# A change to a kernel

A Trainium2 kernel in raw Bass. Each change is traced through the code before it is run; then its result is given, and at the end why.

## The inputs

From the reference program:

~~~python
D_MODEL = 1024
BATCH = 1
SEQ = 256
DEPTH = 2
GRID_W = 64
CTX_LEN = 256
N_MIXERS = 2
N_HEADS = 16
N_KV_HEADS = 4
HEAD_DIM = D_MODEL // N_HEADS
GROUP = N_HEADS // N_KV_HEADS
Q_DIM = N_HEADS * HEAD_DIM
KV_DIM = N_KV_HEADS * HEAD_DIM
WINDOW = 128
BLOCK = 128
ROPE_THETA = 10000.0
ROPE_QUARTER = HEAD_DIM // 4
CONV_WIDTH = 3
D_FF = 2816
N_MOD = 9
RMS_EPS = 1e-6
NEG_INF = -1e30
HALF_STEP = 0.5
DEPTH_2 = 1
HEAD_DIM_2 = 64
ROPE_DIM = HEAD_DIM_2 // 4
ROPE_THETA_2 = 500000.0
NORM_EPS = 1e-6
ATTN_SCALE = HEAD_DIM_2 ** -0.5
NSA_HEADS = 8
NSA_GROUPS = 2
NSA_REP = NSA_HEADS // NSA_GROUPS
CMP_LEN = 32
CMP_STRIDE = 16
CMP_HIDDEN = 256
SEL_BLOCK = 64
SEL_TOPN = 8
WINDOW_2 = 512
WIN_QBLOCK = 128
NSA_QCHUNK = 64
MOBA_HEADS = 8
MOBA_BLOCK = 256
MOBA_TOPK = 3
MOBA_QCHUNK = 16
PAD_MULT = 256
D_FF_2 = ((-(-8 * D_MODEL // 3)) + 255) // 256 * 256
PLE_DIM = 256
IN_COLS = sum(IN_SPLITS)
IN_CUTS = tuple(int(c) for c in np.cumsum(IN_SPLITS)[:-1])
def setup_inputs(seed=0):
    out = dict(first_inputs(seed))
    for name, value in second_inputs(seed + 1).items():
        if name != "x":
            out[name + "_2"] = value
    return out
def setup_inputs(seed=0):
    import zlib
    import numpy as np
    out = dict(_drawn_inputs(seed))
    spreads = {}
    factors = {'attn_sink': 8.0,
     'nsa_q_gain_2': 7.18,
     'nsa_kc_gain_2': 8.0,
     'nsa_ks_gain_2': 8.0,
     'nsa_kw_gain_2': 8.0,
     'nsa_pe_k_2': 8.0,
     'nsa_pe_v_2': 3.951,
     'moba_q_gain_2': 7.178,
     'moba_k_gain_2': 8.0,
     'g_ple_2': 3.98}
    for name, (base, spread) in spreads.items():
        noise = np.random.default_rng([zlib.crc32(name.encode()), seed]).standard_normal(out[name].shape)
        drawn = base * np.exp(spread * noise) if base else spread * noise
        out[name] = __import__('jax').numpy.asarray(drawn.astype(out[name].dtype))
    for name, factor in factors.items():
        out[name] = (out[name] * factor).astype(out[name].dtype)
    return out
~~~

## The kernel

This version passes the check below. Parts that the changes do not touch are left out, as marked.

~~~python
from collections import namedtuple
from contextlib import ExitStack
import concourse.bass as bass
from concourse import mybir
F32 = mybir.dt.float32
F32R = mybir.dt.float32r
I32 = mybir.dt.int32
ALU = mybir.AluOpType
ACT = mybir.ActivationFunctionType
P = 128
D = 1024
NC = D // P
S = 256
# ... lines 14 to 19 left out
HD = 64
EPS = 1e-6
UNIT = 2048
# ... lines 23 to 27 left out
PARTS = ((0, 0), (0, 1), (1, 0))
# ... lines 29 to 31 left out
X, Z = 0, 1
COLS = (slice(0, S), slice(S, T2))
# ... lines 34 to 37 left out
    units, first = [], {}
    def phase(name, ul, elems, src=None, at=0, cols=COLS[X]):
        first[name] = len(units)
# ... lines 41 to 81 left out
UNITS, FIRST = weight_units()
COUNT = {name: sum(u.phase == name for u in UNITS) for name in FIRST}
def phase_units(*names):
    return [u for name in names for u in range(FIRST[name], FIRST[name] + COUNT[name])]
# ... lines 86 to 88 left out
for name, n, part in (("gu0a", 2, slice(None)), ("dn0a", 1, slice(None)), ("gu0b", 2, slice(0, 11)),
                      ("dn0bx", 1, slice(0, 6, 2)), ("conv_b", 2, slice(None)), ("conv_outx", 1, slice(0, 2)),
                      ("gu1a", 2, slice(None)), ("dn1a", 1, slice(None)), ("gu1b", 2, slice(0, 11)),
                      ("dn1bx", 1, slice(0, 6, 2)),
                      ("gu2a", 2, slice(None)), ("dn2a", 1, slice(None)), ("gu2b", 2, slice(0, 11)),
                      ("dn2bx", 1, slice(0, 6, 2))):
# ... lines 95 to 106 left out
HI_STARTS, LO_STARTS = (0, 80), (48, 0)
# ... lines 108 to 111 left out
def grows(u):
    return UNITS[u].elems > UNITS[u - 2].elems or UNITS[u - 2].phase == "ple_proj"
def moves_up(u):
    return any(weight_at(u, starts) > weight_at(u - 2, starts) for starts in (HI_STARTS, LO_STARTS))
def sum_out(o):
    return 2 * o + 1
def sum_in(i):
    return 2 * i if i < 7 else i + 6
def build(nc, t, out, vec_at):
# ... lines 121 to 128 left out
    mats = sb("mats", [P, 4, P])
    swap2 = sb("swap2", [P, P])
    ident, mean, head_ones, swap1 = (mats[:, j, :] for j in range(4))
    w_raw = [sb(f"w_raw{j}", [P, UNIT]) for j in range(2)]
    w_hi = [sb(f"w_hi{j}", [P, UNIT + (80, 96)[j]], F32R) for j in range(2)]
    w_lo = [sb(f"w_lo{j}", [P, UNIT + 80], F32R) for j in range(2)]
    sb("fill0", [P, 32])
    x = sb("x", [P, NC, T2])
    gate_tmp = sb("gate_tmp", [P, 2, T2])
    prod = sb("prod", [P, 2, T2])
    sq = sb("sq", [P, 2, T2])
    ssum = sb("ssum", [P, 2, T2])
    tok = sb("tok", [P, 9])
    stats = sb("stats", [P, 5, 64])
# ... lines 143 to 146 left out
    ab = sb("ab", [P, 2, NC, 2])
    ps_g = mem.enter_context(nc.psum_tensor("ps_g", [P, 4, 512], F32))
    ps_s = mem.enter_context(nc.psum_tensor("ps_s", [P, 4, 512], F32))
    ring = [gate_tmp[:, 0, :], gate_tmp[:, 1, :], prod[:, 0, :], prod[:, 1, :]]
    pair_slots = [gate_tmp, prod]
    b1 = ExitStack()
    h1 = [sb(f"h{j}", [P, NC, T2], F32R, b1) for j in range(2)]
# ... lines 154 to 159 left out
    apart = ExitStack()
# ... lines 161 to 169 left out
    h2 = [sb(f"b2_h{j}", [P, NC, S], F32R, b2) for j in range(2)]
# ... lines 171 to 193 left out
    def hi_of(u):
        at = weight_at(u, HI_STARTS)
        return w_hi[u % 2][:, at:at + UNIT]
    def lo_of(u):
        at = weight_at(u, LO_STARTS)
        return w_lo[u % 2][:, at:at + UNIT]
# ... lines 200 to 217 left out
    roots = ssum[:, 1, 0:S]
    two_roots = ssum[:, 1:2, 0:S].to_broadcast([P, 2, S])
    UNROOTED = {5: h1, 6: h2, 7: h3, 8: h2}
    SHIFTED = slice(0, S + 2)
    shift_cols = slice(S, S + 2)
    def unrooted_scale(i, c):
        return ab[:, 0, c, 0:1] if i == 5 else vec(IN2[i], c)
    p_in = x[:, 0:2, S:T2]
    proj = [ps_s[:, 1, :], ps_s[:, 2, :], ps_s[:, 3, :], ps_g[:, 1, :]]
    def own_bank(u):
        return ps_g[:, 3 - u % 2, :].rearrange("p (m n) -> p m n", m=2)
    def rotated(rr):
        return ps_s[:, 2 + rr % 2, :].rearrange("p (a n) -> p a n", a=2)
    def mean_of(s):
        return ps_s[:, s, S:T2]
    def vec(name, j=0, n=1):
        a = vec_at[name] + j
        return vecs[:, a:a + n]
    def mod_at(layer, k):
        a = (layer * N_MOD + k) * NC
        return mod_sb[:, a:a + NC, :]
# ... lines 239 to 245 left out
            return x[:, jp, S:T2]
        return mod_raw[(jp - 8) // 4][:, S * (jp % 4):S * (jp % 4) + S]
# ... lines 248 to 260 stand in the diff
    def last_squares(r, s):
        return slot(3, s) if r % 2 == 0 else pair_of(sq, s)
    def pair_of(a, s):
        return a[:, s, :].rearrange("p (a n) -> p a n", a=2)
# ... lines 265 to 352 left out
    hi_made, lo_made = sem("hi_made"), sem("lo_made")
    half_done, unit_done, evac = sem("half_done"), sem("unit_done"), sem("evac")
# ... lines 355 to 361 left out
    sq_made, sq_added, sums_done, std_made, root_made = (
        [sem(f"{n}_{s}") for s in "xz"] for n in ("sq_made", "sq_added", "sums_done", "std_made", "root_made"))
    tok_turned, tok_kept = sem("tok_turned"), sem("tok_kept")
    ab_made = sem("ab_made")
    n_mult, n_shift, n_high, n_low, o_scaled, o_mult, o_added = (
        [sem(f"{n}_{s}") for s in "xz"]
        for n in ("n_mult", "n_shift", "n_high", "n_low", "o_scaled", "o_mult", "o_added"))
# ... lines 369 to 377 left out
    gates_made, rooted, shift_kept, prod_made = (
        sem(n) for n in ("gates_made", "rooted", "shift_kept", "prod_made"))
    shift_hi, shift_lo = sem("shift_hi"), sem("shift_lo")
# ... lines 381 to 421 left out
    def tensor_program():
        def first_mods():
            pe.wait_ge(cond_made, 1)
            for n in range(4):
                pe.wait_ge(first_in[n], 16)
                for k in range(NC):
                    g = 32 * (k % 4)
                    mm = pe.matmul(ps_g[g:g + 32, n % 2, :], cond[:, k, :], w_first[n][:, :, k, :],
# ... lines 430 to 434 left out
                for m in range(4):
                    mm = pe.matmul(ps_g[:, 2 + n % 2, 2 * m:2 * m + 2], first_rows[n % 2][:, m * P:(m + 1) * P],
                                   vec("add_groups", 0, 2), start=True, stop=True)
                mm.then_inc(first_turned, 1)
        def sums(r, s):
# ... lines 440 to 467 stand in the diff
                        if beside is not None:
                            beside((half * mt + m) * kc // 2 + k - half * kc // 2)
# ... lines 470 to 476 stand in the diff
                mm.then_inc(half_done if half == 0 else unit_done, 1)
        def token_unit(u, acts, beside=None):
            w = [w_.rearrange("p (k n) -> p k n", k=NC) for w_ in (hi_of(u), lo_of(u))]
            pe.wait_ge(lo_made, 2 * u + 2)
            pe.wait_ge(evac, u - 1)
            for i in range(UNITS[u].cols.start // P, UNITS[u].cols.stop // P):
                for k in range(NC):
                    if beside is not None:
                        beside(i * NC + k)
                    for n, (wp, ap) in enumerate(PARTS):
                        mm = pe.matmul(ps_g[:, 2 * (u % 2) + i // 2, S * (i % 2):S * (i % 2) + S],
# ... lines 488 to 492 left out
        def feature_phase(name, acts, kc, mt, ready=None, beside=None):
            for n, u in enumerate(phase_units(name)):
                feature_unit(u, acts, kc, mt, ready if n == 0 else None,
                             None if beside is None else lambda at, n=n: beside(n, at))
        def root_at(i, sums_i):
            def beside(n, at):
                if (n, at) == sums_i:
                    sums(sum_in(i), X)
            return beside
# ... lines 502 to 509 left out
        def ffn(f, i, h, hid):
# ... lines 511 to 515 left out
            elif f < 3:
                feature_phase(f"gu{f}ax", h, NC, 2, normed(i, X),
                              norms_at(Z, i - 1, i, "gux"))
# ... lines 519 to 526 stand in the diff
            by_tile = lambda k: pe.wait_ge(half_lo, halves_by(k, f"gu{f}b"))
            if f < 3:
# ... lines 529 to 648 left out
        BANKS = (2, 3, 0)
# ... lines 650 to 673 left out
        def compress_second():
# ... lines 675 to 679 left out
            for g in range(2):
                for m in range(2):
                    mm = pe.matmul(ps_s[0:15, 1, S + g * HD:S + (g + 1) * HD], hid_c[:, 1, m, g * 15:g * 15 + 15],
                                   vec("cw2_v", m * HD, HD), start=(m == 0), stop=(m == 1))
            mm.then_inc(c_second, 1)
        def kc_sum():
            pe.wait_ge(kc_squared, 1)
            pe.matmul(ps_s[:, 1, KC], head_ones, kc_tmp, start=True, stop=True).then_inc(kc_summed, 1)
        def kc_swap():
# ... lines 689 to 698 stand in the diff
            sum_rows(range(4))
            feature_unit(a[5], h2, NC, 2)
# ... lines 701 to 749 left out
        def ple():
# ... lines 751 to 754 left out
            for pair in range(NC // 2):
                for m in (2 * pair, 2 * pair + 1):
                    for k in range(2):
                        for n, (wp, ap) in enumerate(PARTS):
                            mm = pe.matmul(proj[pair][:, S * (m % 2):S * (m % 2) + S], w[wp][:, k, m * P:(m + 1) * P],
# ... lines 760 to 763 left out
            root = root_at(8, (0, 2))
            for u in phase_units("ple_gate"):
                feature_unit(u, h2, NC, 2, normed(8, X) if UNITS[u].ul == 0 else None,
                             lambda at, n=UNITS[u].ul: root(n, at), one_bank=True)
        sums(sum_in(0), X)
        first_mods()
        ffn(0, 0, h1, hid1)
        conv()
# ... lines 772 to 780 stand in the diff
        ffn(4, 7, h3, hid2)
        ple()
    def vector_program():
# ... lines 784 to 811 left out
        def low_half(u, n):
            if u < len(UNITS):
                half = UNITS[u].elems // 2
                cols = slice(n * half, (n + 1) * half)
                dve.wait_ge(hi_made, 2 * u + n + 1)
                dve.tensor_tensor(lo_of(u)[:, cols], w_raw[u % 2][:, cols], hi_of(u)[:, cols].bitcast(F32),
                                  ALU.subtract).then_inc(lo_made, 1)
# ... lines 819 to 821 left out
        def low_ahead(u):
            low_half(u + 3, 0)
        def low_put_off(u):
            if grows(u + 2):
                low_ahead(u - 1)
            low_half(u + 2, 1)
            low_ahead(u)
# ... lines 829 to 833 left out
            product(mod_raw[g % 2][:], g, X, dump).then_inc(mod_step, 1)
        def mod_product_z(g):
# ... lines 836 to 842 stand in the diff
            needed = 2 * ((layer * N_MOD + k + 1) * NC - N_FIRST)
            if needed > 0:
                dve.wait_ge(mod_step, needed)
        def scale_out(o):
            layer, k, n, weight = OUT[o]
            mods_there(layer, k)
# ... lines 849 to 863 stand in the diff
            dve.scalar_tensor_tensor(ab[:, 0], mod_at(layer, k + 1), 1.0, g_at(layer, n),
                                     ALU.add, ALU.mult).then_inc(ab_made, 1)
        def scale_in(i):
            layer, k, n = IN[i]
            mods_there(layer, k + 1)
            dve.scalar_tensor_tensor(ab[:, 0], mod_at(layer, k + 1), 1.0, g_at(layer, n),
                                     ALU.add, ALU.mult).then_inc(ab_made, 1)
# ... lines 871 to 881 left out
        def out_pairs(o, s, pairs):
            for n in range(0, len(pairs), 2):
                out_mults(o, s, pairs[n:n + 2])
                out_adds(o, s, pairs[n:n + 2])
        def in_mult(i, s, p):
            if p == 0:
                dve.wait_ge(root_made[s], sum_in(i) + 1)
            if p >= 2:
                dve.wait_ge(n_low[s], 4 * i + p - 1)
            dve.tensor_tensor(slot(p, s), x[:, 2 * p:2 * p + 2, COLS[s]], spread_of(s),
                              ALU.mult).then_inc(n_mult[s], 1)
        def in_low(i, s, h, p):
            two = slice(2 * p, 2 * p + 2)
            dve.wait_ge(n_high[s], 4 * i + p + 1)
            dve.tensor_tensor(h[1][:, two, COLS[s]], slot(p, s), h[0][:, two, COLS[s]].bitcast(F32),
# ... lines 897 to 907 stand in the diff
        def beside(code, o, i, s, h):
            for word in code.split():
# ... lines 910 to 921 left out
        def turn_of(u, hid=None, keep_off=False, ahead=None):
            ph, ul = UNITS[u].phase, UNITS[u].ul
            cs = UNITS[u].cols
            s = stream_of(u)
            j = u % 2
            if ph[:3] in ("gu3", "gu4"):
                dve.wait_ge(unit_done, u + 1)
# ... lines 929 to 938 stand in the diff
                    dve.scalar_tensor_tensor(prod[:, j, cs], prod[:, j, cs], stats[:, j, 1:2], gate_tmp[:, j, cs],
                                             ALU.add, ALU.mult).then_inc(prod_made, 1)
                else:
                    dve.tensor_tensor(prod[:, j, cs], prod[:, j, cs], gate_tmp[:, j, cs], ALU.mult).then_inc(prod_made, 1)
# ... lines 943 to 959 left out
            elif ph == "dn4a" or ph[:2] == "dn" and ph[3] == "b":
# ... lines 961 to 964 left out
                dve.tensor_tensor(d, d, ps_g[:, 2 * j, cs], ALU.add).then_inc(evac, 1)
            elif ph == "w_out":
                d = x[:, 2 * ul:2 * ul + 2, 0:S]
                dve.wait_ge(unit_done, u + 1)
                dve.tensor_tensor(d, d, ps_g[:, 2 * j:2 * j + 2, 0:S], ALU.add).then_inc(evac, 1)
            elif ph in ("w_in_a", "w_in_d") or ph == "w_in_b" and ul == 0:
                dst = {"w_in_a": qk, "w_in_b": qk[:, 16:18, :], "w_in_d": gates}[ph]
                dve.wait_ge(unit_done, u + 1)
# ... lines 973 to 979 stand in the diff
            if ph == "dn4b" and ul % 2:
                unrooted_low(8, ul // 2)
            if ahead is not None:
# ... lines 983 to 1010 left out
            if ph in SCALES_IN and ul == 1:
                scale_out(SCALES_IN[ph])
                scale_in(SCALES_IN[ph] + 1)
        SCALES_IN = {"dn0bx": 0, "conv_outx": 1, "dn1bx": 2, "dn2bx": 3}
# ... lines 1015 to 1021 stand in the diff
        def window(us, codes, o, i, s, hid=None):
# ... lines 1023 to 1096 left out
        def attn_layer():
# ... lines 1098 to 1114 left out
            dve.wait_ge(evac, kz + 1)
            dve.tensor_copy(k1[:, :, S:T2], k_raw[:, :, S:T2]).then_inc(rot_made, 1)
            dve.tensor_scalar(vec("neg_sink", 0, 16), vec("sink", 0, 16), -1.0, None, ALU.mult).then_inc(neg_made, 1)
            turn_of(kz)
            low_ahead(kz)
            dve.wait_ge(neg_made, 1)
# ... lines 1121 to 1127 stand in the diff
            ins.then_inc(angle_step, 1)
            dve.wait_ge(angle_step, steps[0])
        pos_f, turns_f, kf, ang = (sq[:, 0, 0:S], sq[:, 0, S:T2], sq[:, 1, 0:S], sq[:, 1, S:T2])
# ... lines 1131 to 1154 left out
        BANKS = (2, 3, 0)
# ... lines 1156 to 1162 left out
        def rotate2(pairs, n0):
            for n, pair in enumerate(pairs):
# ... lines 1165 to 1167 left out
                dve.tensor_tensor(ring[pair % 4].rearrange("p (a n) -> p a n", a=2),
                                  ps_s[:, BANKS[n0 + n], :].rearrange("p (a n) -> p a n", a=2),
                                  rope2[:, 1:2, :].to_broadcast([P, 2, S]), ALU.mult).then_inc(r_sin, 1)
            for n, pair in enumerate(pairs):
                two = qk[:, 2 * pair:2 * pair + 2, :]
                dve.wait_ge(r_cos, pair + 1)
                dve.wait_ge(r_sin, pair + 1)
# ... lines 1175 to 1181 stand in the diff
            dve.wait_ge(gn_hi, 1)
            dve.tensor_tensor(gn[1], gate_n[:], gn[0].bitcast(F32), ALU.subtract).then_inc(gn_lo, 1)
# ... lines 1184 to 1269 left out
        def ple():
# ... lines 1271 to 1274 left out
            for u in phase_units("ple_gate"):
# ... lines 1276 to 1283 left out
                dve.tensor_tensor(x[:, two, 0:S], x[:, two, 0:S], yt[:, two, :], ALU.add).then_inc(pair_added, 1)
                low_half(u + 2, 1)
                low_ahead(u)
        def split_p():
            dve.wait_ge(p_hi, 1)
            dve.tensor_tensor(p_r[1][:], p_in, p_r[0][:].bitcast(F32), ALU.subtract).then_inc(p_lo, 1)
        def last_of(name):
# ... lines 1291 to 1297 stand in the diff
        dve.wait_ge(x_in, 16)
        first_norm()
# ... lines 1300 to 1314 left out
        window(phase_units("dn1bz"), BESIDE_DVE["dnz"], 2, 3, X)
        window(phase_units("gu2ax"), BESIDE_DVE["gux"], 2, 3, Z, hid1)
# ... lines 1317 to 1340 stand in the diff
        up_phase()
        turns(phase_units("w_out"), last_off=True)
        low_put_off(last_of("w_out"))
        keep_roots(7)
        split_p()
        ffn_units(4, hid2, last_off=True)
        ple()
    def scalar_program():
        def high_half(u, n):
            if u < len(UNITS):
                half = UNITS[u].elems // 2
                cols = slice(n * half, (n + 1) * half)
                if n == 0:
                    act.wait_ge(raw_in[u % 2], 16 * (u // 2 + 1))
                if u >= 2:
                    act.wait_ge(unit_done if n or grows(u) or moves_up(u) else half_done, u - 1)
                act.activation(hi_of(u)[:, cols], w_raw[u % 2][:, cols], ACT.Copy).then_inc(hi_made, 1)
# ... lines 1358 to 1360 left out
        def high_ahead(u):
            high_half(u + 3, 0)
        def high_put_off(u):
            if grows(u + 2):
                high_ahead(u - 1)
            high_half(u + 2, 1)
            high_ahead(u)
        def squares(r, s, p, src):
            if p == 0 and r:
                act.wait_ge(sums_done[s], r)
            into = pair_of(ssum if p == 0 else sq, s)
            if p == 3 and r in LAST_APART[s] and r % 2 == 0:
                into = last_squares(r, s)
            elif p >= 2:
                act.wait_ge(sq_added[s], added_ahead(r, s) + p - 1)
            act.activation(into, src[:, 2 * p:2 * p + 2, COLS[s]], ACT.Square).then_inc(sq_made[s], 1)
        def first_mods():
# ... lines 1378 to 1387 left out
            for n in range(4):
# ... lines 1389 to 1391 left out
                act.activation(first_rows[n % 2], ps_g[:, n % 2, :], ACT.Copy).then_inc(copied_by_pe, 1)
            high_half(0, 0)
            for p in range(4):
                if p == 2:
                    high_half(0, 1)
# ... lines 1397 to 1403 stand in the diff
            if p == 0:
                act.wait_ge(ab_made, 2 * o + 2)
            if p >= 2:
                act.wait_ge(o_added[s], 4 * o + p - 1)
            for a in range(2):
                ins = act.activation(slot(p, s)[:, a, :], y[:, 2 * p + a, COLS[s]], ACT.Copy,
                                     scale=ab[:, 1, 2 * p + a, s:s + 1])
            ins.then_inc(o_scaled[s], 1)
# ... lines 1412 to 1414 left out
        def taken_in(i, s, h, p):
# ... lines 1416 to 1418 left out
            if i < 6:
                layer, k, n = IN[i]
                act.wait_ge(ab_made, 2 * i + 1)
                for a in range(2):
                    c = 2 * p + a
                    ins = act.activation(slot(p, s)[:, a, :], slot(p, s)[:, a, :], ACT.Identity,
                                         bias=mod_at(layer, k)[:, c, s:s + 1], scale=ab[:, 0, c, s:s + 1])
                ins.then_inc(n_shift[s], 1)
                act.wait_ge(n_shift[s], 4 * i + p + 1)
# ... lines 1428 to 1435 stand in the diff
                    sqrt_ready()
                elif word == "R":
                    root(sum_out(o), s)
                elif word == "V":
                    root(sum_in(i), s)
                elif word[0] == "s":
                    scaled(o, s, int(word[1]))
                elif word[0] == "q":
# ... lines 1444 to 1471 stand in the diff
            s = stream_of(u)
            j = u % 2
            if ph[:3] == "gu3":
                act.wait_ge(rooted, ROOTED[u] + 1)
                act.activation(gate_tmp[:, j, cs], gate_tmp[:, j, cs], ACT.Silu,
                               bias=stats[:, j, 0:1]).then_inc(gate_made, 1)
# ... lines 1478 to 1480 left out
            elif ph[:2] == "gu" or ph[:7] == "conv_cu":
                act.wait_ge(unit_done, u + 1)
                if u >= 2:
                    act.wait_ge(evac, u - 1)
                act.activation(gate_tmp[:, j, cs], ps_g[:, 2 * j, cs],
                               ACT.Silu if ph[:2] == "gu" else ACT.Copy).then_inc(gate_made, 1)
            elif ph[:2] == "dn" and ph[3] == "a" and ph != "dn4a":
                act.wait_ge(unit_done, u + 1)
# ... lines 1489 to 1494 stand in the diff
                act.wait_ge(unit_done, u + 1)
                if ul == 0:
                    act.activation(k_raw[:, :, cs], ps_g[:, 2 * j:2 * j + 2, cs], ACT.Copy).then_inc(evac, 1)
                else:
                    act.activation(v_tok1[:, 2 * s:2 * s + 2, :], ps_g[:, 2 * j + s, :].rearrange("p (a n) -> p a n", a=2),
                                   ACT.Copy).then_inc(evac, 1)
# ... lines 1501 to 1535 left out
            elif ph[:7] == "conv_cu":
                act.wait_ge(evac, u + 1)
                act.activation(y[:, ul, cs], wide[:, j, s, 1:S + 1], ACT.Copy,
                               scale=vec("conv_w", NC + ul)).then_inc(conv_mid, 1)
            elif ph == "conv_b":
                act.wait_ge(evac, u + 1)
                act.activation(hid[0][:, 2 * ul:2 * ul + 2, :], prod[:], ACT.Copy).then_inc(half_hi, 1)
# ... lines 1543 to 1556 stand in the diff
            for u, code in zip(us, codes, strict=True):
                before, evacuated, turned = (code or "||").split("|")
                beside(before, o, i, s, h1)
# ... lines 1560 to 1599 left out
        def attn_layer():
# ... lines 1601 to 1606 left out
            high_ahead(kz)
            turn_of(vz, keep_off=True)
# ... lines 1609 to 1615 stand in the diff
                (pos_i[:], t["positions"].partition_broadcast(P)),
                (to_row[:], t["to_row"]),
# ... lines 1618 to 1632 left out
        def row_squares(pairs):
            for pair in pairs:
                act.wait_ge(evac, FIRST["w_in_a"] + pair + 1)
                if pair >= 4:
                    act.wait_ge(r_summed, 1)
# ... lines 1638 to 1646 stand in the diff
            load_tables(3, 5)
            high_ahead(a[1])
# ... lines 1649 to 1651 left out
            act.activation(gn[0], gate_n[:], ACT.Copy).then_inc(gn_hi, 1)
# ... lines 1653 to 1709 left out
        def sigmoids(ul):
            for tiles in (slice(2 * ul, 2 * ul + 2), slice(NC + 2 * ul, NC + 2 * ul + 2)):
                ins = act.activation(gates[:, tiles, :], gates[:, tiles, :], ACT.Sigmoid)
            ins.then_inc(gates_made, 1)
        def up_phase():
            for u in phase_units("w_up"):
# ... lines 1716 to 1720 left out
                act.activation(h2[0][:, 2 * ul:2 * ul + 2, :], merged, ACT.Copy).then_inc(merge_hi, 1)
                high_ahead(u)
        def last_of(name):
# ... lines 1724 to 1730 stand in the diff
        for p in range(4):
            squares(sum_in(0), Z, p, x)
# ... lines 1733 to 1745 left out
        window(phase_units("dn1bz"), BESIDE_ACT["dnz"], 2, 3, X)
        window(phase_units("gu2ax"), BESIDE_ACT["gux"], 2, 3, Z, hid1)
# ... lines 1748 to 1759 stand in the diff
        act.wait_ge(evac, D_UNITS[-1] + 1)
        sigmoids(0)
# ... lines 1762 to 1769 left out
        ffn_units(4, hid2, last_off=True)
# ... lines 1771 to 1773 left out
    def pool_program():
# ... lines 1775 to 1781 left out
        def adds(r, s):
            for p in range(1, 4):
                add(r, s, p)
# ... lines 1785 to 1795 left out
        def cosines(pairs):
            for pair in pairs:
                two = qk[:, 2 * pair:2 * pair + 2, :]
                pool.wait_ge(r_swapped, pair + 1)
                pool.tensor_tensor(two, two, rope2[:, 0:1, :].to_broadcast([P, 2, S]), ALU.mult).then_inc(r_cos, 1)
        adds(sum_in(0), X)
        adds(sum_in(0), Z)
        for o, given, taken in ((0, "dnz", "cux"), (1, "outz", "gux"), (2, "dnz", "gux"), (3, "dnz", "kvq")):
            adds(sum_out(o), X)
            window(BESIDE_ACT[given], o, X, 1 if given == "outz" else 2)
# ... lines 1806 to 1812 stand in the diff
        adds(sum_in(7), X)
        adds(sum_in(8), X)
# ... lines 1815 to 1838 left out
    t, cols, vec_at = {}, [], {}
# ... lines 1840 to 1851 left out
    two = lambda a: np.tile(a, 2)
# ... lines 1853 to 1881 left out
        for half in range(2):
# ... lines 1883 to 1940 left out
    gu, dn = i["w_ffn_in_2"][0], i["w_ffn_out_2"][0]
# ... lines 1942 to 1958 left out
~~~

## The check

Each version is built for the chip and then run in the instruction-level simulator with its race detector on. The run must end, and the outputs must be finite and agree with the reference within bounds. A version can fail by a data race, a semaphore race, a deadlock, NaN or inf, wrong values, a read of memory that it has not written, or a refusal by the build. The simulator fills memory that was never written with NaN and refuses most reads of bytes that still belong to an earlier tile.

## Change 1, to the kernel above

~~~diff
--- before.py
+++ after.py
@@ -248,13 +248,34 @@
     IN = [(0, 0, 0), (0, 3, 2), (0, 6, 4), (1, 0, 0), (1, 3, 2), (1, 6, 4)]
     IN2 = {6: "g_mix", 7: "g_ffn", 8: "g_ple"}
     OUT = [(0, 2, 1, 0.5), (0, 5, 3, 1.0), (0, 8, 5, 0.5), (1, 2, 1, 0.5), (1, 5, 3, 1.0), (1, 8, 5, 0.5)]
+    def chunk_of(i, c):
+        return 4 * 5 + NC * (i - 5) + c
     def stream_of(u):
         return Z if UNITS[u].cols == COLS[Z] else X
     def slot(p, s):
         return pair_slots[p % 2][:, :, COLS[s]]
+    def bare_slot(p):
+        return pair_slots[p % 2][:, :, COLS[p // 2]]
+    def tile_of(u, m):
+        ph, ul = UNITS[u].phase, UNITS[u].ul
+        if ph == "gu3a" and ul == 2:
+            return ps_s[:, 2 + m, :]
+        return ps_g[:, 2 * (u % 2) + m, :]
+    def quarter_of(u):
+        bank = (2 * (FIRST["w_in_a"] % 2) + UNITS[u].ul) % 4
+        return ps_g[:, bank, :].rearrange("p (m n) -> p m n", m=2)
+    def mean_for(r, s):
+        return mean_of(Z) if s == X and r in (sum_in(5), sum_in(6)) else mean_of(s)
+    def square_place(p):
+        return pair_of((ssum, sq)[p % 2], p // 2)
+    SPLIT_BEFORE = (FIRST["gu3a"], FIRST["w_in_a"])
+    def in_quarter(u):
+        return UNITS[u].phase == "w_in_a" and UNITS[u].ul < 4
     LAST_APART = ({sum_in(i) for i in range(5)} | {sum_out(4), sum_out(5)},
                   {sum_in(i) for i in range(5)} | {sum_out(o) for o in range(4)})
     def adds_of(r, s):
+        if s == X and r in (sum_in(5), sum_in(6)):
+            return 0
         return 2 if r in LAST_APART[s] else 3
     def added_ahead(r, s):
         return sum(adds_of(n, s) for n in range(r))
@@ -440,28 +461,74 @@
             if r == 0:
                 pe.wait_ge(consts_in, 48)
             pe.wait_ge(sq_added[s], added_ahead(r + 1, s))
-            summed = [pair_of(ssum, s)[:, a, :] for a in range(2)]
-            if r in LAST_APART[s]:
-                pe.wait_ge(sq_made[s], 4 * r + 4)
-                summed += [last_squares(r, s)[:, a, :] for a in range(2)]
+            apart = r in LAST_APART[s]
             if r:
                 pe.wait_ge(root_made[s], r)
-            for n, part in enumerate(summed):
-                mm = pe.matmul(mean_of(s), mean, part, start=(n == 0), stop=(n == len(summed) - 1))
+            if apart and r % 2 == 0:
+                pe.wait_ge(sq_made[s], 4 * r + 4)
+            for a in range(2):
+                mm = pe.matmul(mean_of(s), mean, pair_of(ssum, s)[:, a, :], start=(a == 0), stop=(a == 1 and not apart))
+            if apart:
+                if r % 2:
+                    pe.wait_ge(sq_made[s], 4 * r + 4)
+                for a in range(2):
+                    mm = pe.matmul(mean_of(s), mean, last_squares(r, s)[:, a, :], start=False, stop=(a == 1))
             mm.then_inc(sums_done[s], 1)
+        def stay_busy(times):
+            for n in range(times):
+                pe.matmul(ps_s[:, 3, :], mean, mats[:].rearrange("p a n -> p (a n)"), start=True, stop=True)
         def turn_roots():
             pe.wait_ge(root_made[X], sum_in(6) + 1)
             for j in range(2):
                 mm = pe.matmul(ps_s[:, Z, j:j + 1], roots[:, j * P:(j + 1) * P], ident[:, 0:1], start=True, stop=True)
             mm.then_inc(tok_turned, 1)
         def normed(i, s):
-            return lambda k: pe.wait_ge(n_low[s], 4 * i + k // 2 + 1)
+            if i < 5:
+                return lambda k: pe.wait_ge(n_low[s], 4 * i + k // 2 + 1)
+            return lambda k: pe.wait_ge(n_low[s], chunk_of(i, k) + 1)
+        def place_of(u, m, cs, one_bank):
+            if in_quarter(u):
+                return quarter_of(u)[:, m, :]
+            return own_bank(u)[:, m, :] if one_bank else tile_of(u, m)[:, cs]
+        def pair_sums(i, p):
+            pe.wait_ge(sq_made[X], 4 * sum_in(i) + p + 1)
+            if p == 0:
+                pe.wait_ge(root_made[X], sum_in(i))
+            for a in range(2):
+                mm = pe.matmul(mean_for(sum_in(i), X), mean, square_place(p)[:, a, :], start=(p == 0 and a == 0), stop=(p == 3 and a == 1))
+            if p == 3:
+                mm.then_inc(sums_done[X], 1)
+        def feature_pair(u0, acts, i, one_bank=False):
+            ready = normed(i, X)
+            w = [[w_[u % 2][:].rearrange("p (k n) -> p k n", k=NC) for w_ in (w_hi, w_lo)] for u in (u0, u0 + 1)]
+            cs = SHIFTED if UNITS[u0].phase[:3] == "gu3" else UNITS[u0].cols
+            for two in range(NC // 2):
+                if two:
+                    pair_sums(i, two - 1)
+                if two == 3:
+                    pair_sums(i, 3)
+                for e, u in enumerate((u0, u0 + 1)):
+                    if two % 2 == 0:
+                        pe.wait_ge(lo_made, 2 * u + two // 2 + 1)
+                    if two == 0 and u >= 2:
+                        pe.wait_ge(evac, u0)
+                    for m in range(2):
+                        for k in (2 * two, 2 * two + 1):
+                            if e == 0 and m == 0:
+                                ready(k)
+                            for n, (wp, ap) in enumerate(PARTS):
+                                mm = pe.matmul(place_of(u, m, cs, one_bank), w[e][wp][:, k, m * P:(m + 1) * P],
+                                               acts[ap][:, k, cs],
+                                               start=(k == 0 and n == 0 and not (one_bank and m)),
+                                               stop=(k == NC - 1 and n == 2 and (m == 1 or not one_bank)))
+                    if two % 2:
+                        mm.then_inc(half_done if two == 1 else unit_done, 1)
         def feature_unit(u, acts, kc, mt, ready=None, beside=None, one_bank=False):
             w = [w_[:, 0:kc * mt * P].rearrange("p (k n) -> p k n", k=kc) for w_ in (hi_of(u), lo_of(u))]
             cs = SHIFTED if UNITS[u].phase[:3] == "gu3" else UNITS[u].cols
             for half in range(2):
                 pe.wait_ge(lo_made, 2 * u + half + 1)
-                if half == 0 and u >= 2:
+                if half == 0 and u >= 2 and not (UNITS[u].phase == "gu3a" and UNITS[u].ul == 2 or in_quarter(u)):
                     pe.wait_ge(evac, u - 2 if u > FIRST["ple_gate"] else u - 1)
                 for m in range(mt):
                     for k in range(half * kc // 2, (half + 1) * kc // 2):
@@ -470,7 +537,7 @@
                         if ready is not None and m == 0:
                             ready(k)
                         for n, (wp, ap) in enumerate(PARTS):
-                            at = own_bank(u)[:, m, :] if one_bank else ps_g[:, 2 * (u % 2) + m, cs]
+                            at = place_of(u, m, cs, one_bank)
                             mm = pe.matmul(at, w[wp][:, k, m * P:(m + 1) * P], acts[ap][:, k, cs],
                                            start=(k == 0 and n == 0 and not (one_bank and m)),
                                            stop=(k == kc - 1 and n == 2 and (m == mt - 1 or not one_bank)))
@@ -519,8 +586,14 @@
                 feature_phase(f"gu{f}az", h, NC, 2, normed(i, Z))
             if f == 3:
                 pe.wait_ge(shift_lo, 1)
-            feature_phase(f"gu{f}a", h, NC, 2, normed(i, X) if f >= 3 else None,
-                          {3: root_at(5, (1, 0)), 4: root_at(7, (0, 13))}.get(f))
+            if f == 3:
+                first = FIRST["gu3a"]
+                feature_pair(first, h, i)
+                for u in phase_units("gu3a")[2:]:
+                    feature_unit(u, h, NC, 2)
+            else:
+                feature_phase(f"gu{f}a", h, NC, 2, normed(i, X) if f >= 3 else None,
+                              {4: root_at(7, (0, 13))}.get(f))
             feature_phase(f"dn{f}a", hid, n0, 1, lambda k: pe.wait_ge(
                 half_lo, halves_by(k, f"gu{f}a", f"gu{f}ax", f"gu{f}az")))
             feature_phase(f"gu{f}b", h, NC, 2)
@@ -689,10 +762,10 @@
             pe.wait_ge(kc_step, 2)
             pe.matmul(ps_s[:, 1, KC], swap2[:], kc, start=True, stop=True).then_inc(kc_swapped, 1)
         def projections():
-            root = root_at(6, (1, 0))
             a, b, c = phase_units("w_in_a"), phase_units("w_in_b"), phase_units("w_in_c")
-            for u in a[:4]:
-                feature_unit(u, h2, NC, 2, normed(6, X) if u == a[0] else None, lambda at, n=UNITS[u].ul: root(n, at))
+            feature_pair(a[0], h2, 6, one_bank=True)
+            for u in a[2:4]:
+                feature_unit(u, h2, NC, 2, one_bank=True)
             branch_matmuls()
             turn_roots()
             feature_unit(a[4], h2, NC, 2)
@@ -772,9 +845,12 @@
         ffn(1, 2, h1, hid1)
         ffn(2, 3, h1, hid1)
         attn_layer()
+        stay_busy(1)
         sums(sum_out(4), X)
+        stay_busy(6)
         ffn(3, 5, h1, hid1)
         sums(sum_out(5), X)
+        stay_busy(6)
         projections()
         up_phase()
         feature_phase("w_out", h2, NC, 2, lambda k: pe.wait_ge(merge_lo, k // 2 + 1))
@@ -836,7 +912,7 @@
             product(mod_raw[g % 2][:], g, Z, mod_raw[g % 2][:]).then_inc(mod_step, 1)
         def root(r, s, into=None):
             dve.wait_ge(std_made[s], r + 1)
-            dve.reciprocal(ps_s[:, s, 0:S] if into is None else into, mean_of(s)).then_inc(root_made[s], 1)
+            dve.reciprocal(ps_s[:, s, 0:S] if into is None else into, mean_for(r, s)).then_inc(root_made[s], 1)
         def spread_of(s):
             return ps_s[:, s:s + 1, 0:S].to_broadcast([P, 2, S])
         def mods_there(layer, k):
@@ -849,15 +925,6 @@
             dve.scalar_tensor_tensor(ab[:, 1], mod_at(layer, k), weight, g_at(layer, n),
                                      ALU.mult, ALU.mult).then_inc(ab_made, 1)
         def root_out(o, s):
-            if o > 3:
-                scale_out(o)
-            if o == 4:
-                layer, k, n = IN[5]
-                scale_in(5)
-                dve.wait_ge(ab_made, 11)
-                dve.wait_ge(shift_hi, 1)
-                dve.tensor_tensor(h1[1][:, :, shift_cols], mod_at(layer, k)[:, :, 0:1].to_broadcast([P, NC, 2]),
-                                  h1[0][:, :, shift_cols].bitcast(F32), ALU.subtract).then_inc(shift_lo, 1)
             root(sum_out(o), s)
         def first_scale_of_norm():
             layer, k, n = IN[0]
@@ -897,11 +964,48 @@
                               ALU.subtract).then_inc(n_low[s], 1)
         def unrooted_low(i, p):
             h = UNROOTED[i]
-            dve.wait_ge(n_high[X], 4 * i + p + 1)
             for c in (2 * p, 2 * p + 1):
-                ins = dve.scalar_tensor_tensor(h[1][:, c, 0:S], x[:, c, 0:S], unrooted_scale(i, c),
-                                               h[0][:, c, 0:S].bitcast(F32), ALU.mult, ALU.subtract)
-            ins.then_inc(n_low[X], 1)
+                dve.wait_ge(n_high[X], chunk_of(i, c) + 1)
+                dve.scalar_tensor_tensor(h[1][:, c, 0:S], x[:, c, 0:S], unrooted_scale(i, c),
+                                         h[0][:, c, 0:S].bitcast(F32), ALU.mult, ALU.subtract).then_inc(n_low[X], 1)
+        def ahead_of_border(o):
+            scale_out(o)
+            if o == 4:
+                layer, k, n = IN[5]
+                scale_in(5)
+                dve.wait_ge(ab_made, 11)
+                dve.wait_ge(shift_hi, 1)
+                dve.tensor_tensor(h1[1][:, :, shift_cols], mod_at(layer, k)[:, :, 0:1].to_broadcast([P, NC, 2]),
+                                  h1[0][:, :, shift_cols].bitcast(F32), ALU.subtract).then_inc(shift_lo, 1)
+        def bare_mult(o, p):
+            dve.wait_ge(o_scaled[X], 4 * o + p + 1)
+            if p == 0:
+                dve.wait_ge(root_made[X], sum_out(o) + 1)
+            dve.tensor_tensor(bare_slot(p), bare_slot(p), spread_of(X), ALU.mult).then_inc(o_mult[X], 1)
+        def bare_add(o, p):
+            two = x[:, 2 * p:2 * p + 2, 0:S]
+            dve.wait_ge(o_mult[X], 4 * o + p + 1)
+            dve.tensor_tensor(two, two, bare_slot(p), ALU.add).then_inc(o_added[X], 1)
+        def back_and_in(o, i, last):
+            if grows(last + 2):
+                low_ahead(last - 1)
+            root(sum_out(o), X)
+            bare_mult(o, 0)
+            bare_add(o, 0)
+            bare_mult(o, 1)
+            unrooted_low(i, 0)
+            bare_add(o, 1)
+            bare_mult(o, 2)
+            unrooted_low(i, 1)
+            bare_add(o, 2)
+            low_half(last + 2, 1)
+            bare_mult(o, 3)
+            unrooted_low(i, 2)
+            bare_add(o, 3)
+            unrooted_low(i, 3)
+            low_ahead(last)
+            keep_roots(i)
+            low_half(last + 3, 1)
         def keep_roots(i):
             root(sum_in(i), X, roots)
             dve.wait_ge(root_made[X], sum_in(i) + 1)
@@ -929,10 +1033,11 @@
                 if HALVED[u] >= 2:
                     dve.wait_ge(half_lo, HALVED[u] - 1)
                 if ph[2] == "3":
-                    dve.tensor_copy(stats[:, j, 0:2], ps_g[:, 2 * j:2 * j + 2, S]).then_inc(shift_kept, 1)
+                    both = ps_s[:, 2:4, S] if ph == "gu3a" and ul == 2 else ps_g[:, 2 * j:2 * j + 2, S]
+                    dve.tensor_copy(stats[:, j, 0:2], both).then_inc(shift_kept, 1)
                     dve.wait_ge(shift_kept, ROOTED[u] + 1)
-                dve.tensor_tensor(gate_tmp[:, j, cs], ps_g[:, 2 * j, cs], roots, ALU.mult).then_inc(rooted, 1)
-                dve.tensor_tensor(prod[:, j, cs], ps_g[:, 2 * j + 1, cs], roots, ALU.mult).then_inc(evac, 1)
+                dve.tensor_tensor(gate_tmp[:, j, cs], tile_of(u, 0)[:, cs], roots, ALU.mult).then_inc(rooted, 1)
+                dve.tensor_tensor(prod[:, j, cs], tile_of(u, 1)[:, cs], roots, ALU.mult).then_inc(evac, 1)
                 dve.wait_ge(gate_made, GATED[u] + 1)
                 dve.wait_ge(evac, u + 1)
                 if ph[2] == "3":
@@ -973,7 +1078,8 @@
                 if ph == "w_in_d" and ul == 0:
                     dve.wait_ge(evac, u)
                 dve.tensor_tensor(dst[:, 2 * ul:2 * ul + 2, :],
-                                  own_bank(u) if ph == "w_in_d" else ps_g[:, 2 * j:2 * j + 2, 0:S], two_roots,
+                                  own_bank(u) if ph == "w_in_d" else quarter_of(u) if in_quarter(u) else ps_g[:, 2 * j:2 * j + 2, 0:S],
+                                  two_roots,
                                   ALU.mult).then_inc(evac, 1)
             if ph == "w_out":
                 unrooted_low(7, ul)
@@ -1015,7 +1121,7 @@
         def turns(us, hid=None, last_off=False):
             for u in us:
                 late = last_off and u == us[-1]
-                turn_of(u, hid, late)
+                turn_of(u, hid, late or u in SPLIT_BEFORE)
                 if not (late or last_off and u == us[-2] and grows(u + 3)):
                     low_ahead(u)
         ROOTED = numbered(phase_units("gu3a", "gu3b", "gu4a", "gu4b"))
@@ -1121,7 +1227,9 @@
             dve.wait_ge(band_in, 16)
             attention(att1)
             low_put_off(vz)
-            turns(phase_units("attn_o"), last_off=True)
+            turns(phase_units("attn_o")[:2])
+            ahead_of_border(4)
+            turns(phase_units("attn_o")[2:], last_off=True)
         steps = [0]
         def step(ins):
             steps[0] += 1
@@ -1175,7 +1283,6 @@
                 dve.tensor_tensor(two, two, ring[pair % 4].rearrange("p (a n) -> p a n", a=2),
                                   ALU.add).then_inc(r_rotated, 1)
         def projections():
-            keep_roots(6)
             a, b, c = phase_units("w_in_a"), phase_units("w_in_b"), phase_units("w_in_c")
             turns(a[:3])
             dve.wait_ge(tables_in, 16 * 5)
@@ -1291,7 +1398,11 @@
             return phase_units(name)[-1]
         def ffn_units(f, hid, last_off=False):
             turns(phase_units(*[n for n in (f"gu{f}az", f"gu{f}a", f"dn{f}a", f"gu{f}b", f"dn{f}bx", f"dn{f}b")
-                                if n in FIRST]), hid, last_off)
+                                if n in FIRST])[:-3 if f >= 3 else None], hid)
+            last = phase_units(f"dn{f}b")[-3:] if f >= 3 else []
+            if f == 3:
+                ahead_of_border(5)
+            turns(last, hid, last_off)
         dve.memset(cond[:], 0.0).then_inc(cond_cleared, 1)
         dve.memset(wide[:, :, :, 0:1], 0.0).then_inc(pads_made, 1)
         dve.memset(wide[:, :, :, S + 1:S + 2], 0.0).then_inc(pads_made, 1)
@@ -1317,24 +1428,9 @@
         ffn_units(2, hid1)
         window(phase_units("dn2bz"), BESIDE_DVE["dnz"], 3, 4, X)
         attn_layer()
-        root_out(4, X)
-        out_pairs(4, X, (0, 1))
-        unrooted_low(5, 0)
-        unrooted_low(5, 1)
-        out_pairs(4, X, (2, 3))
-        unrooted_low(5, 2)
-        unrooted_low(5, 3)
-        low_put_off(last_of("attn_o"))
-        keep_roots(5)
+        back_and_in(4, 5, last_of("attn_o"))
         ffn_units(3, hid1, last_off=True)
-        root_out(5, X)
-        out_pairs(5, X, (0, 1))
-        unrooted_low(6, 0)
-        unrooted_low(6, 1)
-        out_pairs(5, X, (2, 3))
-        unrooted_low(6, 2)
-        unrooted_low(6, 3)
-        low_put_off(last_of("dn3b"))
+        back_and_in(5, 6, last_of("dn3b"))
         projections()
         attention(att2, beside_gates)
         turns(D_UNITS[-1:])
@@ -1397,7 +1493,7 @@
                 taken_in(0, X, h1, p)
         def root(r, s):
             act.wait_ge(sums_done[s], r + 1)
-            act.activation(mean_of(s), mean_of(s), ACT.Sqrt, bias=vec("eps")).then_inc(std_made[s], 1)
+            act.activation(mean_for(r, s), mean_for(r, s), ACT.Sqrt, bias=vec("eps")).then_inc(std_made[s], 1)
         def sqrt_ready():
             act.activation(tok[:, 8:9], tok[:, 8:9], ACT.Sqrt)
         def scaled(o, s, p):
@@ -1428,8 +1524,8 @@
             act.activation(h[0][:, 2 * p:2 * p + 2, COLS[s]], slot(p, s), ACT.Copy).then_inc(n_high[s], 1)
         def unrooted_high(i, p):
             for c in (2 * p, 2 * p + 1):
-                ins = act.activation(UNROOTED[i][0][:, c, 0:S], x[:, c, 0:S], ACT.Copy, scale=unrooted_scale(i, c))
-            ins.then_inc(n_high[X], 1)
+                act.activation(UNROOTED[i][0][:, c, 0:S], x[:, c, 0:S], ACT.Copy,
+                               scale=unrooted_scale(i, c)).then_inc(n_high[X], 1)
         def beside(code, o, i, s, h):
             for word in code.split():
                 if word == "T":
@@ -1444,28 +1540,38 @@
                     back_square(o, s, int(word[1]))
                 else:
                     taken_in(i, s, h, int(word[1]))
-        def back_and_in(o, i):
-            sqrt_ready()
-            if i == 5:
+        def bare_scaled(o, p):
+            act.wait_ge(evac, (FIRST["attn_o"] + p if o == 4 else FIRST["dn3b"] + 2 * p + 1) + 1)
+            act.wait_ge(ab_made, 2 * o + 2)
+            for a in range(2):
+                ins = act.activation(bare_slot(p)[:, a, :], y[:, 2 * p + a, 0:S], ACT.Copy,
+                                     scale=ab[:, 1, 2 * p + a, 0:1])
+            ins.then_inc(o_scaled[X], 1)
+        def ahead_of_border(o):
+            if o == 4:
                 layer, k, n = IN[5]
                 act.activation(h1[0][:, :, shift_cols], mod_at(layer, k)[:, :, 0:1].to_broadcast([P, NC, 2]),
                                ACT.Copy).then_inc(shift_hi, 1)
-            scaled(o, X, 0)
+            bare_scaled(o, 0)
+            bare_scaled(o, 1)
+            sqrt_ready()
+        def back_and_in(o, i, last):
+            if grows(last + 2):
+                high_ahead(last - 1)
+            high_half(last + 2, 1)
             root(sum_out(o), X)
-            scaled(o, X, 1)
+            bare_scaled(o, 3)
             if i == 5:
                 act.wait_ge(ab_made, 11)
-            for p in (0, 1):
+            for p in range(4):
                 act.wait_ge(o_added[X], 4 * o + p + 1)
                 unrooted_high(i, p)
-            scaled(o, X, 2)
-            scaled(o, X, 3)
-            squares(sum_in(i), X, 0, x)
-            squares(sum_in(i), X, 1, x)
-            for p in (2, 3):
-                act.wait_ge(o_added[X], 4 * o + p + 1)
-                unrooted_high(i, p)
-                squares(sum_in(i), X, p, x)
+                if p == 0:
+                    act.wait_ge(sums_done[X], sum_in(i))
+                act.activation(square_place(p), x[:, 2 * p:2 * p + 2, 0:S], ACT.Square).then_inc(sq_made[X], 1)
+            high_ahead(last)
+            root(sum_in(i), X)
+            high_half(last + 3, 1)
         def turn_of(u, hid=None, keep_off=False, ahead=None):
             ph, ul = UNITS[u].phase, UNITS[u].ul
             cs = UNITS[u].cols
@@ -1489,6 +1595,10 @@
                 act.activation(y[:, ul, cs], ps_g[:, 2 * j, cs], ACT.Copy).then_inc(evac, 1)
             elif ph[:8] == "conv_out" or ph == "attn_o":
                 act.wait_ge(unit_done, u + 1)
+                if ph == "attn_o" and ul == 3:
+                    act.wait_ge(sq_added[X], added_ahead(sum_out(4), X) + 2)
+                    act.activation(last_squares(sum_out(4), X), ps_g[:, 2 * j:2 * j + 2, cs],
+                                   ACT.Square).then_inc(sq_made[X], 1)
                 act.activation(y[:, 2 * ul:2 * ul + 2, cs], ps_g[:, 2 * j:2 * j + 2, cs],
                                ACT.Copy).then_inc(evac, 1)
             elif ph[:7] == "attn_kv":
@@ -1543,14 +1653,14 @@
             elif ph[:2] == "dn" and ph[2:4] in ("0b", "1b", "2b", "3b") and ul % 2:
                 act.wait_ge(evac, u + 1)
                 squares(sum_out((0, 2, 3, 5)[int(ph[2])]), s, ul // 2, y)
-            elif ph[:8] == "conv_out" or ph == "attn_o":
+            elif ph[:8] == "conv_out" or ph == "attn_o" and ul < 3:
                 act.wait_ge(evac, u + 1)
                 squares(sum_out(4 if ph == "attn_o" else 1), s, ul, y)
         ROOTED = numbered(phase_units("gu3a", "gu3b", "gu4a", "gu4b"))
         def turns(us, hid=None, last_off=False):
             for u in us:
                 late = last_off and u == us[-1]
-                turn_of(u, hid, late)
+                turn_of(u, hid, late or u in SPLIT_BEFORE)
                 if not (late or last_off and u == us[-2] and grows(u + 3)):
                     high_ahead(u)
         def window(us, codes, o, i, s, hid=None):
@@ -1609,7 +1719,12 @@
             attention(att1)
             high_put_off(vz)
             act.wait_ge(i_kept, NC)
-            turns(phase_units("attn_o"), last_off=True)
+            o = phase_units("attn_o")
+            turns(o[:2])
+            ahead_of_border(4)
+            turns(o[2:3])
+            bare_scaled(4, 2)
+            turns(o[3:], last_off=True)
         def load_tables(a, b):
             loads = [
                 (gate_n[:], t["gate_n"]),
@@ -1638,9 +1753,8 @@
                 act.activation(ring[pair % 4].rearrange("p (a n) -> p a n", a=2), qk[:, 2 * pair:2 * pair + 2, :],
                                ACT.Square).then_inc(r_square, 1)
         def projections():
-            root(sum_in(6), X)
             a, b, c = phase_units("w_in_a"), phase_units("w_in_b"), phase_units("w_in_c")
-            turn_of(a[0])
+            turn_of(a[0], keep_off=True)
             load_tables(0, 3)
             high_ahead(a[0])
             turn_of(a[1])
@@ -1724,7 +1838,16 @@
             return phase_units(name)[-1]
         def ffn_units(f, hid, last_off=False):
             turns(phase_units(*[n for n in (f"gu{f}az", f"gu{f}a", f"dn{f}a", f"gu{f}b", f"dn{f}bx", f"dn{f}b")
-                                if n in FIRST]), hid, last_off)
+                                if n in FIRST])[:-3 if f >= 3 else None], hid)
+            last = phase_units(f"dn{f}b")[-3:] if f >= 3 else []
+            if f == 3:
+                ahead_of_border(5)
+                turns(last[:1], hid)
+                turn_of(last[1], hid)
+                bare_scaled(5, 2)
+                turns(last[2:], hid, last_off)
+            else:
+                turns(last, hid, last_off)
         first_mods()
         high_split(1)
         act.wait_ge(ctx_in, 16)
@@ -1748,12 +1871,9 @@
         ffn_units(2, hid1)
         window(phase_units("dn2bz"), BESIDE_ACT["dnz"], 3, 4, X)
         attn_layer()
-        back_and_in(4, 5)
-        high_put_off(last_of("attn_o"))
-        root(sum_in(5), X)
+        back_and_in(4, 5, last_of("attn_o"))
         ffn_units(3, hid1, last_off=True)
-        back_and_in(5, 6)
-        high_put_off(last_of("dn3b"))
+        back_and_in(5, 6, last_of("dn3b"))
         projections()
         attention(att2, beside_gates)
         turn_of(D_UNITS[-1])
@@ -1806,7 +1926,6 @@
             window(BESIDE_ACT[taken], o, Z, 0)
         for o in (4, 5):
             adds(sum_out(o), X)
-            adds(sum_out(o) + 1, X)
         pool.wait_ge(r_normed, 14)
         pool.wait_ge(sines_made, 1)
         cosines(range(7))
~~~

### Trace

1. Hunks in diff order.
- Helpers: `chunk_of`, `bare_slot`, `tile_of` (ps_s banks 2, 3 for gu3a ul 2), `quarter_of`, `mean_for`, `square_place`, `SPLIT_BEFORE`; `adds_of` gives 0 for sum_in(5), sum_in(6) on X.
- PE: `sums` reordered; `stay_busy` writes ps_s bank 3; `normed` counts chunks for i>=5; new `pair_sums` and `feature_pair`; `feature_unit` skips one evac wait and uses `place_of`.
- `ffn(3)` and `projections` start with `feature_pair`; `stay_busy` calls added.
- DVE: `root` via `mean_for`; scales moved to `ahead_of_border`; `unrooted_low` per chunk; `back_and_in`; `keep_off` for SPLIT_BEFORE units.
- ACT: `unrooted_high` per chunk, `bare_scaled`, `back_and_in`, attn_o ul 3 squared from PSUM.
- Pool: `adds(sum_out(o) + 1, X)` removed.

2. Pool against squares. sum_in(5), sum_in(6) no longer receive adds, and `adds_of` returns 0 for exactly those on X. `pair_sums` waits `sq_made[X]` at 4*sum_in(i)+p+1, and ACT makes one increment per p in `back_and_in`. For i=5, sum_in = 10, p=0 waits 41: rounds 0 to 9 at four each give 40. The counts agree.

3. n_high and n_low. For i=5, c=0 `chunk_of` is 20, so the wait is 21; norms 0 to 4 on X leave 4*5 = 20. i=6 begins at 28, i=7 at 36. Each chunk increments once on both engines, so the scheme is consistent.

4. Mean placement. For X rounds 10 and sum_in(6), PE accumulates into ps_s[:,1,S:T2], ACT takes the square root there and DVE reciprocates from there; `keep_roots` writes ssum[:,1,0:S]. `square_place` uses ssum and sq: p=0 ssum X columns, p=1 sq X, p=2 ssum Z (columns S:T2), p=3 sq Z. roots occupies ssum[:,1,0:S], which p=0 also uses. It is written after `std_made`, which follows `sums_done` from p=3's matmul, so the reads of the squares precede it.

5. Weight schedule around the border. Let u0 = last+1, so the pair is last+1, last+2. DVE makes last+2's second half in `low_half(last + 2, 1)`, then `low_ahead(last)` = half 0 of last+3, then `low_half(last + 3, 1)`. The turn of u0 is in SPLIT_BEFORE, so its own second-half call is meant to be off. PE waits lo_made 2u+1 at two=0 and 2u+2 at two=2. The increments come in that order, and no cycle shows: high_half(last+3,0) waits at most for unit u0, whose matmuls depend on work ACT has already issued.

6. Which bytes does `feature_pair` read? Its view is `w_[u % 2][:].rearrange("p (k n) -> p k n", k=NC)`. The declarations are `w_hi[j]`: `UNIT + (80, 96)[j]`, that is 2128 and 2144 columns; `w_lo[j]`: `UNIT + 80` = 2128. With k=8, n becomes 266 or 268, not 256. All divide by 8, so the rearrange is accepted.
The writers use `hi_of(u)` and `lo_of(u)`, that is `at:at + UNIT`, contiguous with 256 columns per k; `feature_unit` reads the same slices. So `feature_pair` reads k=1 from column 266 where the unit holds it from at+256, k=7 from 1862 to 2118 where it belongs at at+1792. The start offset is also ignored. The weights multiplied are wrong for every unit in both pairs. The body of `weight_at` is left out, but no single start makes stride 266 equal stride 256.

7. Does the shifted stride also break the ordering of halves? The halves are protected at column at+1024. In the pair, k=3 of w_lo covers 798 to 1054, and k=4 begins at 1064 (1072 for w_hi[1]).
 - PE finishes two=1 for u0 and increments half_done. In `high_half(last + 3, 0)`, ACT waits `unit_done if n or grows(u) or moves_up(u) else half_done` at last+2, the pair's first increment of half_done, then writes hi columns at to at+1024 of the same buffer. With start 80 that is 80 to 1104; PE still has k=4 of u0 to read, starting at 1064 or 1072. With lo start 48, `low_ahead(last)` writes 48 to 1072 while k=4 reads from 1064.
 - Is that write held back otherwise? ACT reaches it after the p=3 squares, which wait o_added, not PE's two=2 matmuls. DVE reaches its part after `unrooted_low(i, 3)`, which PE does not gate. Only half_done connects them, and its increment precedes the k=4 read.
 - gu3a+2 and gu3a+0 share a phase, so `grows` is not expected to force unit_done; whether `moves_up` does depends on the unprinted `weight_at`.

8. The other direction, if lo start is 0 for last+2: `low_half(last + 2, 1)` writes 1024 to 2048, and PE at e=1, two=1, k=3, m=1 reads 926 to 1054. PE has waited lo_made only at 2u+1 for that unit, plus n_low for chunk 3. In DVE order, `unrooted_low(i, 1)` comes before `bare_add(o, 2)` and `low_half(last + 2, 1)`, so the read and write of 1024 to 1054 are unordered.
If `weight_at` gave the printed starts as they stand, they would pair (hi, lo) for u0 as (0, 48) or (80, 0), and each gives an overlap under step 7 when half_done is the wait. The true half boundary is therefore no longer a boundary for PE.

9. Unwritten columns. k=7 of w_lo reads up to 2118. If starts never exceed 48, `lo_of` fills only up to 2096, and columns 2096 to 2117 would be NaN. Whether `weight_at` adds anything to the starts is not printed. This read comes later than the k=3 and k=4 accesses of steps 7 and 8.

10. Remaining places. `stay_busy` writes ps_s bank 3 with a start flag, 4*128 = 512 fp32, one bank, before the gu3a ul 2 tile there; PE issues both and matmuls complete in program order, as the Trainium skill's TensorE page states. `mats` is fp32 on both operands, legal for fp32 matmul. attn_o ul 3 squares PSUM from ACT, which ACT may read.

11. Ranking. The view in `feature_pair` is certain to be wrong on every schedule. Its first detectable effect is access to weight columns that ACT or DVE is writing for another half without an ordering wait; wrong numbers would show only at the final comparison, and a NaN from unwritten padding is possible. The forecast is a data race on the weight buffers, with finite wrong values or NaN as the alternatives.

Verdict before the run: it fails with a data race (chance of passing: 4 in 100).

### Result

The version read memory that it had not written, or went out of bounds.

~~~text
RuntimeError: Attempt to read data for sbuf tensor w_lo0 (id: 13) accessed memory that's partially uninitialized
~~~

## Trying a fix

Step 6 found it: `feature_pair` views all 2128 columns of `w_lo0` with stride 266. The view also reads columns outside the slice that `lo_of` fills, matching "partially uninitialized". The repair needs the slices that `hi_of(u)` and `lo_of(u)` name, with start and stride 256.

~~~diff
--- before.py
+++ after.py
@@ -501,5 +501,5 @@
         def feature_pair(u0, acts, i, one_bank=False):
             ready = normed(i, X)
-            w = [[w_[u % 2][:].rearrange("p (k n) -> p k n", k=NC) for w_ in (w_hi, w_lo)] for u in (u0, u0 + 1)]
+            w = [[w_.rearrange("p (k n) -> p k n", k=NC) for w_ in (hi_of(u), lo_of(u))] for u in (u0, u0 + 1)]
             cs = SHIFTED if UNITS[u0].phase[:3] == "gu3" else UNITS[u0].cols
             for two in range(NC // 2):
~~~

Each view now spans exactly `UNIT` = 8 * 256 written columns, so tiles k=0 to 3 lie in the first half and k=4 to 7 in the second. The waits on `lo_made` and the increments of `half_done` then guard the bytes read. No count or allocation changes. The remaining risk is a second fault in the moved border work, such as an order over `ps_s` bank 3 or the squares, whose left-out neighbours cannot be checked. Chance of passing: 87 in 100.

The patched version passed the check.

The run confirms that slicing through `hi_of(u)` and `lo_of(u)` removes the unwritten read and that the change's border work passes with it; the patched version was not run on a chip. The patch cures the fault, adds no wait and gives up no part of the change. No other printed view has the slip. Which end of the view the message meant is not shown: the message gives no column.

## Why change 1 failed

The rule is that a view must take its start and its stride from the slice that the writers fill, since a padded buffer's margin need not hold anything. It comes from the message and from the code of `hi_of` and `lo_of`. Before the change `feature_unit` read through those same slices, so no read reached the margin.

A chip would be harmed (not run): by the code, k=1 starts at 266 instead of `at + 256`, and no start makes stride 266 equal 256, so the products are wrong.

The trace in hindsight. Step 6 found the faulty view and its numbers hold. The ranking in step 11 went wrong. Step 9 says "This read comes later than the k=3 and k=4 accesses", which is true of the k=7 tail but looks only at the tail. It never asked about the head: with a start of 48 the view reads columns 0 to 47 at k=0, before any access of steps 7 and 8, and they are unwritten unless an earlier unit in that buffer started lower. The printed `LO_STARTS` (48, 0) were enough to raise that question, though not to settle it.

Step 11 then put the race first, though steps 7 and 8 make it conditional on which starts the unprinted `weight_at` picks. The message reports an unwritten read, and no run shows a race. The overlaps of steps 7 and 8 stem from the same view, so the patched version does not have them: its k=4 starts at `at + 1024`, the half boundary.

Step 4 also misplaces the squares. `pair_of` takes `a[:, s, :]`, so p=2 fills all of `ssum[:, 1, :]` and p=0 fills `ssum[:, 0, :]`; it is p=2, not p=0, that shares `ssum[:, 1, 0:S]` with `roots`. The ordering it argues from `std_made` covers p=2 as well, so this slip did not decide the verdict.

To carry over. When new code views a padded buffer whole while its writers fill an offset slice, compare the view's stride and both its ends with the written columns, and rank a read of margin bytes that no writer may have filled, at either end, before a race between accesses that come later.
